# A change to a kernel

A Trainium2 kernel in raw Bass. Each change is traced through the code before it is run; then its result is given, and at the end why.

## The inputs

From the reference program:

~~~python
D_MODEL = 1024
BATCH = 1
SEQ = 512
DEPTH = 1
CHUNK = 64
EPS = 1e-6
N_BRANCH = 2
CONV_DIM = D_MODEL
CONV_WIDTH = 3
SSM_EXPAND = 2
D_SSM = SSM_EXPAND * D_MODEL
SSM_HEAD_DIM = 64
SSM_HEADS = D_SSM // SSM_HEAD_DIM
SSM_GROUPS = 8
SSM_STATE = 128
SSM_CONV_WIDTH = 4
SSM_CONV_DIM = D_SSM + 2 * SSM_GROUPS * SSM_STATE
DT_MIN = 1e-3
DT_MAX = 1e-1
D_FF = 4 * D_MODEL
N_MOD = 6
N_HEADS_A = 8
HEAD_DIM_A = 64
N_IDX_HEADS = 16
IDX_DIM = 64
TOPK_MAX = 256
N_HEADS_B = 8
QK_NOPE_DIM = 64
QK_ROPE_DIM = 32
V_DIM_B = 64
Q_LORA = 384
KV_LORA = 256
D_MIX = N_HEADS_A * HEAD_DIM_A + N_HEADS_B * V_DIM_B
D_FF_2 = 2816
ROPE_THETA = 10000.0
Q_BLOCK = 128
PROJ_SIZES = (
    N_HEADS_A * HEAD_DIM_A,
    HEAD_DIM_A,
    HEAD_DIM_A,
    N_IDX_HEADS * IDX_DIM,
    IDX_DIM,
    N_IDX_HEADS,
    Q_LORA,
    KV_LORA,
    QK_ROPE_DIM,
)
D_PROJ = sum(PROJ_SIZES)
_drawn_inputs = setup_inputs
def setup_inputs(seed=0):
    out = dict(first_inputs(seed))
    for name, value in second_inputs(seed + 1).items():
        if name != "x":
            out[name + "_2"] = value
    return out
def setup_inputs(seed=0):
    import zlib
    import numpy as np
    out = dict(_drawn_inputs(seed))
    spreads = {}
    factors = {'ssm_conv_b': 8.0,
     'd_skip': 4.972,
     'g_q_lat_2': 5.78,
     'g_kv_lat_2': 3.131,
     'g_ffn2_2': 3.033}
    for name, (base, spread) in spreads.items():
        noise = np.random.default_rng([zlib.crc32(name.encode()), seed]).standard_normal(out[name].shape)
        drawn = base * np.exp(spread * noise) if base else spread * noise
        out[name] = __import__('jax').numpy.asarray(drawn.astype(out[name].dtype))
    for name, factor in factors.items():
        out[name] = (out[name] * factor).astype(out[name].dtype)
    return out
~~~

## The kernel

This version passes the check below. Parts that the changes do not touch are left out, as marked.

~~~python
from contextlib import ExitStack
import numpy as np
import concourse.bass as bass
from concourse import mybir
T = 512
KT = 8
HEADS_A = 8
HEADS_B = 8
IDX_HEADS = 16
TOPK = 128
GROUPS = 8
HID1 = 32
HID2 = 22
PACE = [2] * 40
LATE_POOL = 3
N_POOL = 24
PAR = [("b_ada", 48), ("ln1", 8), ("ln2", 8), ("conv_w", 24), ("ssm_w", 128), ("ssm_b", 32),
       ("ssm_norm", 16), ("fnorm", 8), ("gf1", 8), ("gmix", 8), ("gq", 3), ("gkv", 2), ("gf2", 8),
       ("gfin", 8), ("dskip", 16), ("dt_bias", 1), ("a_log", 1)]
PAR_AT = {}
PAR_N = 0
for _name, _n in PAR:
    PAR_AT[_name] = PAR_N
    PAR_N += _n
def cols(start, n=128):
    return list(range(start, start + n))
def units():
    out = []
    def k8(name, cs, k0=0, n=KT):
        out.append([(name, 128 * (k0 + k), cs) for k in range(n)])
    def group(g):
        for i in range(2):
            k8("w_in", cols(7168 + 128 * (2 * g + i)))
        k8("w_in", cols(9216 + 128 * g))
        k8("w_in", cols(10240 + 128 * g))
        for i in range(2):
            k8("w_in", cols(5120 + 128 * (2 * g + i)))
# ... lines 38 to 55 left out
    for j in range(8):
        k8("w_o", cols(128 * j))
    for half in range(2):
        for i in range(16):
            k8("w_up", cols(128 * (16 * half + i)))
        for j in range(8):
            for c in range(2):
                k8("w_down", cols(128 * j), 16 * half + 8 * c)
    def ffn(gate, up, down):
        for i in range(HID2):
            k8(gate, cols(128 * i))
            k8(up, cols(128 * i))
        for j in range(8):
            for k0, n in ((0, 8), (8, 8), (16, 6)):
                k8(down, cols(128 * j), k0, n)
# ... lines 71 to 74 left out
    def halves(base, heads, start, dim, step):
        return [sum((cols(base + step * h + start + dim // 2 * n, dim // 2) for h in heads), []) for n in range(2)]
# ... lines 77 to 98 left out
class Lane:
    def __init__(self, sem):
        self.sem, self.n, self.todo = sem, 0, []
    def put(self, what, after=(), mark=True):
        waits = [a for a in after if a is not None]
        if mark:
            self.n += 1
        self.todo.append((what, waits, (self.sem, 1) if mark else None))
        return (self.sem, self.n)
    def dma(self, out, in_, slot, after=()):
        waits = [a for a in after if a is not None]
        slot.n += 16
        self.todo.append((lambda e: e.dma_start(out, in_), waits, (slot.sem, 16)))
        return (slot.sem, slot.n)
    def wait(self, *after):
        self.todo.append((None, [a for a in after if a is not None], None))
    def play(self, eng):
        had = {}
        for what, waits, signal in self.todo:
            for sem, count in waits:
                if had.get(sem, 0) < count:
                    eng.wait_ge(sem, count)
                    had[sem] = count
            if what is not None:
                i = what(eng)
                if signal is not None:
                    i.then_inc(signal[0], signal[1])
class Slot:
    def __init__(self, sem):
        self.sem, self.n = sem, 0
class Split:
    def __init__(self, hi, lo):
        self.hi, self.lo, self.ready = hi, lo, []
def program(nc, d, probe=None, upto=99):
    F, R, I32 = mybir.dt.float32, mybir.dt.float32r, mybir.dt.int32
    ALU, ACT, AX = mybir.AluOpType, mybir.ActivationFunctionType, mybir.AxisListType
    N_UNITS = d["w"].shape[0]
    WIDTH = [len(u[0][2]) for u in units()]
    SIZE = [len(u) * w for u, w in zip(units(), WIDTH)]
    ctx = ExitStack()
    with ctx:
        def sb(name, shape, dt=F):
            return ctx.enter_context(nc.sbuf_tensor(name, shape, dt))
        def sem(name):
            return ctx.enter_context(nc.semaphore(name))
        pe, act, dve, pool, sp = (Lane(sem(n)) for n in ("pe", "act", "dve", "pool", "sp"))
        par = sb("par", [128, PAR_N])
        ident = sb("ident", [128, 128])
        ones = sb("ones", [128, 128])
        small = sb("small", [128, 256])
        WORDS = 52304
        RING = 5
        UAT = WORDS - 8192
        RAT = UAT - 2048 * RING
        BASE = nc.sbuf_base
        placed = []
        UAT = WORDS - 8192
        def area(at, n, dt=F):
            assert at + n <= (WORDS if at >= RAT else RAT), (at, n)
            placed.append(nc.alloc_sbuf_tensor_at(f"a{len(placed)}", [128, n], dt, offset=BASE + 4 * at))
            return placed[-1][:, :]
        PS = ctx.enter_context(nc.psum_tensor("PS", [128, 8, 512], F))
        bank = [PS[:, b, :] for b in range(8)]
        def P(name, i, n=1):
            return par[:, PAR_AT[name] + i:PAR_AT[name] + i + n]
        def split_at(at):
            return Split(area(at, 512, R), area(at + 512, 512, R))
        U = [split_at(UAT + 1024 * k) for k in range(KT)]
        def mm(out, lhsT, rhs, start, stop, after=(), mark=False):
            return pe.put(lambda e: e.matmul(out, lhsT, rhs, start=start, stop=stop), after, mark)
        def tr(out, in_, after=(), mark=False, k=128):
            return pe.put(lambda e: e.transpose(out, in_, ident[0:k, 0:k]), after, mark)
        def acti(out, in_, func, after=(), scale=None, bias=None, accum=None):
            kw = {}
            if scale is not None:
                kw["scale"] = scale
            if bias is not None:
                kw["bias"] = bias
            if accum is not None:
                kw["accum_out"] = accum
            return act.put(lambda e: e.activation(out, in_, func, **kw), after)
        def tt(lane, out, a, b, op, after=()):
            return lane.put(lambda e: e.tensor_tensor(out, a, b, op), after)
        def ts(lane, out, a, s1, op0, after=(), s2=None, op1=None):
            if op1 is None:
                return lane.put(lambda e: e.tensor_scalar(out, a, s1, None, op0), after)
            return lane.put(lambda e: e.tensor_scalar(out, a, s1, s2, op0, op1), after)
        def stt(lane, out, a, s, b, op0, op1, after=(), accum=None):
            if accum is None:
                return lane.put(lambda e: e.scalar_tensor_tensor(out, a, s, b, op0, op1), after)
            return lane.put(lambda e: e.scalar_tensor_tensor(out, a, s, b, op0, op1, accum_out=accum),
                            after)
        def memset(lane, out, v, after=()):
            return lane.put(lambda e: e.memset(out, v), after)
        def to_split(s, src, after, free=(), lane=None):
            h = acti(s.hi, src, ACT.Copy, list(after) + list(free))
            lo = tt(lane or dve, s.lo, src, s.hi.bitcast(F), ALU.subtract, [h] + list(after) + list(free))
            s.ready = [h, lo]
            return lo
        W_RAW = [area(RAT + 2048 * i, 1024) for i in range(RING)]
        W_LO = [area(RAT + 2048 * i, 1024, R) for i in range(RING)]
        W_HI = [area(RAT + 2048 * i + 1024, 1024, R) for i in range(RING)]
        w_slot = [Slot(sem(f"w{i}")) for i in range(RING)]
        loaded, split, used = [], [], []
        n_two = [i for i, u in enumerate(units()) if u[0][0] == "w_in_2"][0]
        to_pool = {1, 3} | set(range(n_two, n_two + N_POOL))
        def load(u):
            while len(loaded) < min(u + 1, N_UNITS):
                v = len(loaded)
                i, n = v % RING, SIZE[v]
                gone = [used[v - RING]] if v >= RING else []
                loaded.append(sp.dma(W_RAW[i][:, 0:n], d["w"][v, :, 0:n], w_slot[i], gone))
        def need(u):
            while len(split) < min(u + 1, N_UNITS):
                v = len(split)
                i, n = v % RING, SIZE[v]
                h = acti(W_HI[i][:, 0:n], W_RAW[i][:, 0:n], ACT.Copy, [loaded[v]])
                lane = pool if v in to_pool else dve
                lo = tt(lane, W_LO[i][:, 0:n], W_RAW[i][:, 0:n], W_HI[i][:, 0:n].bitcast(F), ALU.subtract, [h])
                split.append([h, lo])
        def ahead():
            u = len(used)
            load(u + RING - 1)
            need({4: 6}.get(u, u + 3))
            return u
        class Gemm:
            banks = [0, 1, 2]
            turn = 0
            free = [[] for _ in range(8)]
        def next_bank():
            b = Gemm.banks[Gemm.turn % len(Gemm.banks)]
            Gemm.turn += 1
            return b
        def cell(u, blk, x, out, first, last, after, mark):
            n = WIDTH[u]
            wh, wl = (w[u % RING][:, n * blk:n * blk + n] for w in (W_HI, W_LO))
            out = out[0:n]
            mm(out, wh, x.hi, first, False, split[u][0:1] + x.ready + list(after))
            mm(out, wh, x.lo, False, False)
            return mm(out, wl, x.hi, False, last, split[u][1:], mark)
        def product(xs, b=None, first=True, last=True):
            u = ahead()
            b = next_bank() if b is None else b
            for k, x in enumerate(xs):
                start, end = first and k == 0, k == len(xs) - 1
                done = cell(u, k, x, bank[b], start, last and end, Gemm.free[b] if start else (), end)
            used.append(done)
            return b, done
        def side(n, xs, bs=None):
            u = ahead() if used else 0
            bs = bs or [next_bank() for _ in range(n)]
            got = [None] * n
            for k, x in enumerate(xs):
                for i in range(n):
                    end = k == KT - 1
                    got[i] = cell(u + i, k, x, bank[bs[i]], k == 0, end,
                                  Gemm.free[bs[i]] if k == 0 else (), end)
            used.extend(got)
            return list(zip(bs, got))
        def rsqrt(x, at, after):
            n = x.shape[-1]
            y, a, b = (small[:, at + i * n:at + (i + 1) * n] for i in range(3))
            t = ts(dve, y.bitcast(I32), x.bitcast(I32), -0.5, ALU.mult, after, 1597463007.0, ALU.add)
            for _ in range(3):
                t = tt(dve, a, y, y, ALU.mult, [t])
                t = stt(dve, b, a, -0.5, x, ALU.mult, ALU.mult, [t])
                t = stt(dve, y, b, 1.5, y, ALU.add, ALU.mult, [t])
            return y, t
        def column_sums(sq, b, after, out, free=()):
            for c in range(4):
                t = tr(bank[b][:, 128 * c:128 * c + 128], sq[:, 128 * c:128 * c + 128],
                       list(after) + list(free), mark=c == 3)
            return dve.put(lambda e: e.tensor_reduce(
                out, bank[b].rearrange("p (a n) -> p a n", a=4), AX.X, ALU.add), [t])
        def broadcast(r, b, after, free=()):
            for c in range(4):
                t = mm(bank[b][:, 128 * c:128 * c + 128], r[:, c:c + 1].broadcast_to([128, 128]), ident[:, :],
                       True, True, list(after) + list(free) + [t_ident], c == 3)
            return t
        one_off = [0]
        def once(lane, out, in_, after=()):
            one_off[0] += 1
            return lane.dma(out, in_, Slot(sem(f"in{one_off[0]}")), after)
        MOD, MODB, G1, G2, DSK, GATE1, TINY, FNG = 0, 48, 96, 104, 112, 128, 136, 200
        X = [area(19456 + 1024 * c, 1024) for c in range(4)]
        TH = [area(24592, 512), area(25104, 512)]
        SILU = area(24592, 1024)
        cB = area(29456, 1024)
        Y2 = [area(30992, 512), area(31504, 512)]
        SQ = [area(32016, 512), area(32528, 512)]
        SQ2 = area(32016, 1024)
        STAGE = [area(1024 * i, 1024) for i in range(16)]
        t_c = once(act, cB, d["c"].partition_broadcast(128))
        t_ident = once(act, ident[:, :], d["ident"])
        t_par = once(act, par[:, :], d["par"])
        t_ones = memset(pool, ones[:, :], 1.0)
        t_x = [once(sp, X[c], d["xt"][c]) for c in range(4)]
        load(0)
        t_ada = {}
        for k in range(KT):
            if k == 1:
                load(3)
            for m in (1, 0):
                t_ada[m, k] = once(sp, STAGE[2 * k + m], d["ada"][8 * m + k])
        load(4)
        def mod(m, j, w, t_w, on=None):
            acc = small[:, MOD + 8 * m + j:MOD + 8 * m + j + 1]
            if on is None:
                return stt(dve, w, w, 0.5, cB, ALU.mult, ALU.mult, [t_w, t_c2], accum=acc)
            t = tt(on, w, w, cB, ALU.mult, [t_w, t_c2])
            return acti(w, w, ACT.Copy, [t], scale=0.5, accum=acc)
        t_th = acti(SILU, cB, ACT.Tanh, [t_c], scale=0.5)
        t_c2 = stt(dve, cB, SILU, 1.0, cB, ALU.add, ALU.mult, [t_th, t_c])
        mean = small[:, TINY:TINY + 4]
        t, t1 = None, t_c2
        for c in range(4):
            if c % 2:
                t1 = stt(dve, SILU, X[c], 1.0, X[c], ALU.mult, ALU.mult, [t_x[c], t1], accum=mean[:, c:c + 1])
            else:
                t = acti(SQ2, X[c], ACT.Square, [t_x[c], t], accum=mean[:, c:c + 1])
        t = ts(dve, mean, mean, 1 / 1024, ALU.mult, [t, t1], 1e-6, ALU.add)
        r, t = rsqrt(mean, TINY + 4, [t])
        t_n = []
        for c in range(4):
            if c % 2:
                t_n.append(acti(X[c], X[c], ACT.Copy, [t], scale=r[:, c:c + 1]))
            else:
                t_n.append(ts(dve, X[c], X[c], r[:, c:c + 1], ALU.mult, [t]))
        t_sc = ts(dve, small[:, MODB + 8:MODB + 16], P("b_ada", 8, 8), 1.0, ALU.add, [t_par])
        need(0)
        t_lo, t_un, t_tr, t_g, t_sh = [], [], [], [], []
        def arriving():
            for s in range(KT + 1):
                if s < KT:
                    for c in range(4):
                        t = tr(bank[4 + s % 4][:, 128 * c:128 * c + 128], X[c][:, 128 * s:128 * s + 128],
# ... lines 335 to 338 left out
                if s > 0:
                    k = s - 1
                    un = TH[k % 2]
                    t_un.append(acti(un, bank[4 + k % 4], ACT.Identity, [t_tr[k], t_g[k], t_sh[k], t_c2] +
                                     t_lo[k - 2:k - 1] * (k > 1), scale=small[:, G1 + k:G1 + k + 1],
                                     bias=small[:, MODB + k:MODB + k + 1]))
                    t_lo.append(to_split(U[k], un, [t_un[k]], lane=pool if 0 < k < KT - 1 else dve))
                if s == 0:
                    need(1)
                if s == 1:
                    need(3)
                    t_m = [mod(m, s, STAGE[2 * s + m], t_ada[m, s]) for m in (1, 0)]
                if s < KT:
                    t_g.append(stt(dve, small[:, G1 + s:G1 + s + 1], small[:, MOD + 8 + s:MOD + 9 + s],
                                   small[:, MODB + 8 + s:MODB + 9 + s], P("ln1", s), ALU.add, ALU.mult, [t_m[0], t_sc]))
                    t_sh.append(tt(dve, small[:, MODB + s:MODB + s + 1], small[:, MOD + s:MOD + s + 1], P("b_ada", s),
                                   ALU.add, [t_m[1], t_par]))
                if s > 0:
                    yield U[s - 1]
        first = side(4, arriving(), [0, 1, 2, 3])
        need(4)
        Y = [split_at(1024 * k) for k in range(KT)]
        PC = [area(8192 + 512 * j, 512) for j in range(8)]
        PSB = [area(12288 + 512 * j, 512) for j in range(8)]
        XS = [[area(16384 + 1024 * i + 512 * n, 512) for n in range(2)] for i in range(2)]
        BT, CT = area(18432, 512), area(18944, 512)
        ABC = [area(19456 + 2048 * i, 2048).rearrange("p (h n) -> p h n", h=4) for i in range(2)]
        XP = [area(23552 + 520 * i, 520) for i in range(2)]
        Z = [area(25616 + 512 * i, 512) for i in range(2)]
        FB = area(26640, 1024).rearrange("p (i n) -> p i n", i=2)
        SO = area(27664, 768)
        XDT = [area(28432 + 512 * i, 512) for i in range(2)]
        XE = [area(29456 + 768 * i, 768) for i in range(2)]
        TMP = area(33040, 384)
        TOK = area(33424, 448).rearrange("p (a h) -> p a h", a=14)
        PAIRS = [(0, 1), (0, 2), (0, 3), (1, 2), (1, 3), (2, 3)]
        t_zero = [memset(pool, XP[i][:, 0:3], 0.0) for i in range(2)]
        t_dsk = ts(dve, small[:, DSK:DSK + 16], P("dskip", 0, 16), 0.5, ALU.mult, [t_par])
        ADA = [area(17408, 1024), area(27664, 1024)]
        ada_left = [(m, j) for m in range(2, 6) for j in range(8)]
        ada_slot = [Slot(sem(f"ada{i}")) for i in range(2)]
        ada_in, ada_sum = [], []
        def more_ada():
            if len(ada_in) < len(ada_left):
                i = len(ada_in)
                m, j = ada_left[i]
                ada_in.append(sp.dma(ADA[i % 2], d["ada"][8 * m + j], ada_slot[i % 2], ada_sum[i - 2:i - 1] if i > 1 else ()))
                if i == 0:
                    return
            if len(ada_sum) < len(ada_left):
                i = len(ada_sum)
                ada_sum.append(mod(*ada_left[i], ADA[i % 2], ada_in[i], pool if i % 2 and i < 24 else None))
        steps = {}
        def step_sizes(b, t):
            H = 32
            tmp = [area(8192 + 512 * i, 512)[0:H, :] for i in range(16)]
            x, a, u, z, z2, q, p, DT, DA, A, FX = tmp[:11]
            E = area(8192 + 512 * 11, 768)[0:H, :]
# ... lines 397 to 498 left out
        before = None
# ... lines 500 to 521 left out
        for _ in sizing:
            pass
        D, O, TT, YD, YO = 3, 4, 5, 6, 7
# ... lines 525 to 531 left out
        free = {"abc": [[], []], "fb": [], "so": [], "xdt": [[], []], "xe": [[], []], "y2": [[], []],
                "sq": [], "tmp": [], "D": [], "O": [], "T": [], "YD": [], "YO": []}
        abc_ready, fb_ready = {}, {}
        def load_abc(g):
            abc_ready[g] = sp.dma(ABC[g % 2].rearrange("p h n -> p (h n)"),
                                  d["scr"][4 * g:4 * g + 4].rearrange("h n -> (h n)").partition_broadcast(128),
                                  abc_slot[g % 2], [steps["scr"]] + free["abc"][g % 2])
        def load_fb(g):
            for r in range(2):
                src = d["scr"][32 + 4 * g + r:32 + 4 * g + 4:2].partition_broadcast(64)
                fb_ready[g] = sp.dma(FB[64 * r:64 * r + 64], src, fb_slot, [steps["scr"]] + free["fb"])
        def decay(g, r):
            e = ABC[g % 2][:, r, :].rearrange("p (a n) -> p a n", a=4)
            neg = TOK[:, 4:8, 4 * g + r].unsqueeze(2).broadcast_to([128, 4, 128])
            t1 = tt(pool, e, e, neg, ALU.subtract, [abc_ready[g], steps["tok"]])
            t2 = pool.put(lambda p: p.affine_select(e, e, [[0, 4], [1, 128]], ALU.is_ge, -1e30, base=0,
                                                    channel_multiplier=-1), [t1])
            yield
            m_ready[g, r] = acti(ABC[g % 2][:, r, :], ABC[g % 2][:, r, :], ACT.Exp, [t2])
        def scan(g):
            B, C, X = BT, CT, XS[g % 2]
# ... lines 553 to 598 left out
            for i in range(2):
                for c in range(4):
                    for r in range(2):
                        cs = slice(128 * c, 128 * c + 128)
                        t_yd = mm(bank[YD][64 * r:64 * r + 64, cs],
                                  XDT[i][:, 128 * c + 64 * r:128 * c + 64 * r + 64],
                                  ABC[g % 2][:, 2 * i + r, cs], True, True,
                                  [mr[2 * i + 1]] + free["YD"], c == 3 and r == 1)
                at = {(0, 1): 0, (0, 2): 128, (0, 3): 256, (2, 3): 384, (1, 2): 512, (1, 3): 640}
                for j in range(1, 4):
                    for s in range(j):
                        n = PAIRS.index((s, j))
                        t_yo = mm(bank[YO][:, 128 * j - 128:128 * j], XE[i][:, 128 * n:128 * n + 128],
                                  SO[:, at[s, j]:at[s, j] + 128], s == 0, s == j - 1,
                                  [xe_ready[i], t_s] + free["YO"], j == 3 and s == 2)
                free["xdt"][i], free["xe"][i] = [t_yd, xe_ready[i]], [t_yo]
                y = Y2[i]
                t1 = tt(dve, TMP, bank[YO][:, 0:384], FB[:, i, 128:512], ALU.mult, [t_yo, fb_ready[g]])
                free["YO"] = [t1]
                t2 = stt(dve, y, X[i], small[:, DSK + 2 * g + i:DSK + 2 * g + i + 1], bank[YD],
                         ALU.mult, ALU.add, [t_yd, t_dsk] + free["y2"][i])
                free["YD"] = [t2]
                t3 = tt(dve, y[:, 128:512], y[:, 128:512], TMP, ALU.add, [t1, t2])
                t4 = tt(dve, y, y, Z[i], ALU.mult, [t3, z_ready[i]])
                z_free[i] = [t4]
                y_ready.append(t4)
                s_ready.append(acti(SQ[i], y, ACT.Square, [t4] + free["sq"]))
                if i == 0:
                    yield
# ... lines 628 to 632 left out
            yield
            ss = small[:, TINY:TINY + 4]
            t6 = column_sums(SQ[1], TT, [t5], ss, free["T"])
            t7 = ts(dve, ss, ss, 1 / 256, ALU.mult, [t6], 4e-6, ALU.add)
            r, t8 = rsqrt(ss, TINY + 4, [t7])
            yield
            yield
# ... lines 640 to 643 left out
            outs = [Y[(2 * g + i) % 8] for i in range(2)]
            h = [acti(outs[i].hi, Y2[i], ACT.Copy, [t10[i]] + y_gone) for i in range(2)]
            yield
            for i in range(2):
                lo = tt(dve, outs[i].lo, Y2[i], outs[i].hi.bitcast(F), ALU.subtract, [h[i]] + y_gone)
                free["y2"][i], outs[i].ready = [lo], [h[i], lo]
        class Late:
            older, newer, scan, decay = iter(()), iter(()), iter(()), iter(())
            def before():
                next(Late.older, None)
                next(Late.newer, None)
            def after(work=iter(())):
                next(Late.newer, None)
                next(Late.decay, None)
                Late.older, Late.newer = Late.newer, work
        def group_units(g, other):
            for n in range(6):
# ... lines 661 to 677 left out
                if n >= 2:
                    Late.decay = decay(g, n - 2)
                    next(Late.decay)
                if n == 4 and g + 1 < GROUPS:
                    load_abc(g + 1)
                if n == 5:
# ... lines 684 to 686 left out
        def z_tile(k, i, b, t):
            th = TH[i]
            t1 = acti(th, bank[b], ACT.Tanh, [t] + th_free[i], scale=0.5)
            yield
            z_ready[k] = stt(dve, Z[k], th, 1.0, bank[b], ALU.add, ALU.mult, [t1] + z_free[k])
            Gemm.free[b], th_free[i] = [z_ready[k]], [z_ready[k]]
            yield
# ... lines 694 to 706 left out
        for j in range(8):
# ... lines 708 to 712 left out
            Late.before()
            t_conv.append(acti(PC[j], bank[b], ACT.Copy, [t]))
            Gemm.free[b] = [t_conv[j]]
            Late.after()
# ... lines 717 to 724 left out
        for j in range(8):
            b, t = product(Y)
            Late.before()
            t_half.append(acti(PSB[j], bank[b], ACT.Copy, [t]))
            Gemm.free[b] = [t_half[j]]
            Late.after()
# ... lines 731 to 734 left out
        GS = [area(20480 + 512 * j, 512) for j in range(8)]
        t_mod = tt(dve, small[:, MODB + 16:MODB + 48], small[:, MOD + 16:MOD + 48], P("b_ada", 16, 32),
                   ALU.add, ada_sum[-2:] + [t_par])
        t_g1 = ts(dve, small[:, GATE1:GATE1 + 8], small[:, MODB + 16:MODB + 24], 0.5, ALU.mult, [t_mod])
        t_g2 = stt(dve, small[:, G2:G2 + 8], small[:, MODB + 32:MODB + 40], 1.0, P("ln2", 0, 8),
                   ALU.add, ALU.mult, [t_mod])
        pc_ready, gs_ready = [], []
        for j in range(16):
            b, t = product(U)
            if j == 0:
                next(Late.scan, None)
            next(scanning, None)
            Late.before()
            i = j % 2
            if j < 8:
                t1 = acti(TH[i], bank[b], ACT.Tanh, [t] + th_free[i], scale=0.5)
                Gemm.free[b] = [t1]
                t2 = stt(dve, PC[j], TH[i], 1.0, PC[j], ALU.add, ALU.mult, [t1, t_conv[j]])
                th_free[i] = [t2]
                pc_ready.append(t2)
            else:
                t1 = acti(GS[j - 8], bank[b], ACT.Tanh, [t] + abc_gone, scale=0.5)
                Gemm.free[b] = [t1]
                gs_ready.append(t1)
            Late.after()
            next(scanning, None)
            if j == 6:
                abc_gone = free["abc"][0] + free["abc"][1]
        u_gone = [t]
        RES = [area(16384 + 512 * j, 512) for j in range(8)]
        gone = xs_free[0] + xs_free[1] + bc_free + abc_gone
        t_r = [once(sp, RES[j], d["x"][j], gone) for j in range(8)]
        MT = [TH[0], TH[1]]
        MX = U
        mt_free = [th_free[0], th_free[1]]
        for j in range(8):
            b, t = product(Y)
            m = MT[j % 2]
            t1 = tt(dve, m, bank[b], PSB[j], ALU.add, [t, t_half[j]] + mt_free[j % 2])
            Gemm.free[b] = [t1]
            t2 = stt(dve, m, GS[j], 1.0, m, ALU.add, ALU.mult, [t1, gs_ready[j]])
            t3 = tt(dve, m, m, PC[j], ALU.add, [t2, pc_ready[j]])
            mt_free[j % 2] = [to_split(MX[j], m, [t3], u_gone)]
        SQA = [area(26624 + 512 * i, 512) for i in range(2)]
        SQT = [area(27648 + 512 * i, 512) for i in range(2)]
        RB, RB1 = area(28672, 512), area(29184, 512)
        TM = [area(30208 + 512 * i, 512) for i in range(7)]
        HID = [split_at(1024 * i) for i in range(16)] + [split_at(20480 + 1024 * i) for i in range(6)]
        tm_free = [[] for _ in range(7)]
        sqt_free = [[], []]
        sqa_free = [[], []]
        rb_free = []
        r_ready = [None] * 8
        def squares(j, scales):
            out = []
            for n, s in enumerate(scales):
                if j == 0:
                    t = acti(SQA[n], RES[j], ACT.Square, [r_ready[j], t_fng] + sqa_free[n], scale=s)
                else:
                    i = (len(scales) * j + n) % 2
                    t = acti(SQT[i], RES[j], ACT.Square, [r_ready[j], t_fng] + sqt_free[i], scale=s)
                    t = tt(dve, SQA[n], SQA[n], SQT[i], ALU.add, [t, sq_ready[n]])
                    sqt_free[i] = [t]
                out.append(t)
            sq_ready[:] = out
        def feed(j, scale, gone):
            h = acti(U[j].hi, RES[j], ACT.Copy, [r_ready[j], t_fng, t_par] + gone, scale=scale)
            lo = stt(dve, U[j].lo, RES[j], scale, U[j].hi.bitcast(F), ALU.mult, ALU.subtract, [h] + gone)
            U[j].ready = [h, lo]
        sq_ready = [None, None]
        t_fng = tt(dve, small[:, FNG:FNG + 8], P("fnorm", 0, 8), P("gf1", 0, 8), ALU.mult, [t_par])
        def root_mean(out):
            m = small[:, TINY:TINY + 4]
            t = column_sums(SQA[0], 6, [sq_ready[0]], m, Gemm.free[6])
            sqa_free[0] = [t]
            t = ts(dve, m, m, 1 / 1024, ALU.mult, [t], 1e-6, ALU.add)
            r, t = rsqrt(m, TINY + 4, [t])
            yield
            t = broadcast(r, 7, [t], Gemm.free[7])
            t = acti(RB, bank[7], ACT.Copy, [t] + rb_free)
            Gemm.free[6], Gemm.free[7] = [t], [t]
            out.append(t)
        last = side(2, MX)
        for j in range(8):
            b, t = last[j] if j < 2 else product(MX)
            r_ready[j] = stt(dve, RES[j], bank[b], small[:, GATE1 + j:GATE1 + j + 1], RES[j], ALU.mult, ALU.add,
                             [t, t_r[j], t_g1])
            Gemm.free[b] = [r_ready[j]]
            squares(j, [1.0])
        t_wo = t
        got = []
        for _ in root_mean(got):
            pass
        for k in range(KT):
            g, sh = small[:, G2 + k:G2 + k + 1], small[:, MODB + 24 + k:MODB + 25 + k]
            xn, un = TM[k % 2], TM[2 + k % 2]
            t3 = tt(dve, xn, RES[k], RB, ALU.mult, [got[0], r_ready[k]] + tm_free[k % 2])
            t_h = acti(U[k].hi, xn, ACT.Identity, [t3, t_g2, t_wo], scale=g, bias=sh)
            t4 = ts(dve, un, xn, g, ALU.mult, [t3, t_g2] + tm_free[2 + k % 2], sh, ALU.add)
            tl = tt(pool if k % 2 else dve, U[k].lo, un, U[k].hi.bitcast(F), ALU.subtract, [t4, t_h, t_wo])
            tm_free[k % 2], tm_free[2 + k % 2] = [t_h, t4], [tl]
            U[k].ready = [t_h, tl]
        Gemm.banks = [0, 1, 2, 3, 4, 5]
        for b in range(3, 6):
            Gemm.free[b] = [t_wo]
        t_down = t_wo
        for half in range(2):
            first = side(2, U) if half == 0 else []
            for i in range(16):
                b, t = first[i] if i < len(first) else product(U)
                k = 4 + i % 2
                t1 = acti(TM[k], bank[b], ACT.Relu, [t] + tm_free[k])
                Gemm.free[b] = [t1]
                t2 = tt(dve, TM[k], TM[k], TM[k], ALU.mult, [t1])
                tm_free[k] = [to_split(HID[i], TM[k], [t2], [t_down])]
            t_up = t
            for j in range(8):
                b, _ = product(HID[0:8], last=False)
                b, t = product(HID[8:16], b, first=False)
                g = small[:, MODB + 40 + j:MODB + 41 + j]
                r_ready[j] = stt(dve, RES[j], bank[b], g, RES[j], ALU.mult, ALU.add, [t, t_mod, r_ready[j]])
                Gemm.free[b] = [r_ready[j]]
                if half == 1:
                    feed(j, small[:, FNG + j:FNG + j + 1], [t_up])
                    squares(j, [1.0, P("fnorm", j)])
            t_down = t
        def ffn(chain, got, aside, down_gone, then):
            first = side(2, U)
            next(chain)
            more = [product(U), product(U)]
            next(chain, None)
            for i in range(HID2):
                (bg, tg), (bu, tu) = (first, more)[i] if i < 2 else (product(U), product(U))
                a, th, c = (3 * (i % 2) + n for n in range(3))
                t1 = tt(dve, TM[a], bank[bg], RB, ALU.mult, [tg, got[0]] + tm_free[a])
                t2 = acti(TM[th], TM[a], ACT.Tanh, [t1] + tm_free[th], scale=0.5)
                t3 = tt(dve, TM[c], bank[bu], RB, ALU.mult, [tu, got[0]] + tm_free[c])
                Gemm.free[bg], Gemm.free[bu] = [t1], [t3]
                t4 = stt(dve, TM[a], TM[th], 1.0, TM[a], ALU.add, ALU.mult, [t2])
                t5 = tt(dve, TM[a], TM[a], TM[c], ALU.mult, [t3, t4])
                tm_free[th], tm_free[c] = [t4], [t5]
                tm_free[a] = [to_split(HID[i], TM[a], [t5], down_gone)]
                next(aside, None)
            rb_free[:] = [t3]
            t_up = tu
            for j in range(8):
                b, _ = product(HID[0:8], last=False)
                product(HID[8:16], b, first=False, last=False)
                b, t = product(HID[16:22], b, first=False)
                r_ready[j] = stt(dve, RES[j], bank[b], 0.25, RES[j], ALU.mult, ALU.add, [t, r_ready[j]])
                Gemm.free[b] = [r_ready[j]]
                then(j, t_up)
            return t
        def two_root_means(out):
            m, q = small[:, TINY:TINY + 4], small[:, TINY + 16:TINY + 20]
            t1 = column_sums(SQA[0], 6, [sq_ready[0]], m, Gemm.free[6])
            t2 = column_sums(SQA[1], 7, [sq_ready[1]], q, Gemm.free[7])
            sqa_free[0], sqa_free[1] = [t1], [t2]
            t1 = ts(dve, m, m, 1 / 1024, ALU.mult, [t1], 1e-6, ALU.add)
            r, t1 = rsqrt(m, TINY + 4, [t1])
            rr = small[:, TINY + 20:TINY + 24]
            t3 = tt(dve, rr, r, r, ALU.mult, [t1])
            t3 = stt(dve, q, q, 1 / 1024, rr, ALU.mult, ALU.mult, [t2, t3])
            t3 = ts(dve, q, q, 1e-6, ALU.add, [t3])
            r2, t3 = rsqrt(q, TINY + 24, [t3])
            t3 = tt(dve, r2, r2, r, ALU.mult, [t3, t1])
            yield
            t1 = broadcast(r, 6, [t1])
            out1.append(acti(RB1, bank[6], ACT.Copy, [t1]))
            t3 = broadcast(r2, 7, [t3, t1])
            out.append(acti(RB, bank[7], ACT.Copy, [t3]))
            Gemm.free[6], Gemm.free[7] = [out1[0]], [out[0]]
        def normed_residual():
            for j in range(8):
                r_ready[j] = stt(dve, RES[j], RES[j], P("fnorm", j), RB1, ALU.mult, ALU.mult,
                                 [out1[0], r_ready[j]] + U[j].ready)
                yield
        def then_mix(j, gone):
            feed(j, P("gmix", j), [gone])
            squares(j, [1.0])
        got, out1 = [], []
        t_down = ffn(two_root_means(got), got, normed_residual(), [t_down], then_mix)
        QI = [split_at(1024 * i) for i in range(4)]
        QI_RAW = [area(1024 * i + 512, 512) for i in range(4)]
        QA = [area(4096 + 512 * i, 512) for i in range(4)]
        KA = [area(6144 + 512 * i, 512) for i in range(2)]
        KI = [split_at(11840 + 1024 * i) for i in range(2)]
        KI_RAW = [area(12352 + 1024 * i, 512) for i in range(2)]
        B_AT, B_N = [0, 128, 384, 768], [128, 256, 384, 512]
        ACC = [area(8192 + B_AT[q], B_N[q]) for q in range(4)]
        VA = area(9472, 256).rearrange("p (a n) -> p a n", a=4)
        WI = area(9728, 64).rearrange("p (a n) -> p a n", a=4)
        COS_A, SIN_A, COS_B, SIN_B = (area(9792 + 512 * i, 512) for i in range(4))
        COS_K, SIN_K = area(31232, 512), area(31744, 512)
        CQ = [split_at(11840 + 1024 * i) for i in range(3)]
        KX = [area(14912, 512), area(15424, 512)]
        TRI = area(31744, 512)
        MX8 = area(16064, 24)
        STAT = area(16088, 64)
        CKV = [split_at(20480 + 1024 * i) for i in range(2)]
        V = [area(22528 + 512 * i, 512) for i in range(4)]
        LAT = [area(24576 + 512 * i, 512) for i in range(4)] + [area(32256, 512)]
        PB = [[area(24576 + 1024 * i + 512 * r, 512) for r in range(2)] for i in range(4)]
        TURN = [[area(at + 512 * i, 512) for i in range(4)] for at in (29184, 22528)]
        PT = [[area(29696 + 1024 * i + 512 * r, 512) for r in range(2)] for i in range(2)]
        QH_ALL, KH_ALL = (area(UAT + 4096 * i, 4096).rearrange("p (h n) -> p h n", h=8) for i in range(2))
        QH, KH = ([x[:, h, :] for h in range(8)] for x in (QH_ALL, KH_ALL))
        ATT = [split_at(11840 + 1024 * i) for i in range(4)] + [split_at(1024 * i) for i in range(4)]
        tm_all = sum(tm_free, [])
        hid_gone = [t_down] + tm_all
        t_tab = [once(sp, x, d["tab"][i], hid_gone)
                 for i, x in enumerate((COS_K, SIN_K, COS_A, SIN_A, COS_B, SIN_B))]
# ... lines 947 to 949 left out
        class Rope:
            def __init__(self, cos, sin, ready):
                self.cos, self.sin, self.ready = cos, sin, ready
                self.i = turns[0] % 2
                turns[0] += 1
                self.m = TURN[self.i]
            def x(self, src, after, lane=None):
                f = turn_free[self.i]
                self.a = [tt(lane or dve, self.m[n], src, c, ALU.mult, after + self.ready + f)
                          for n, c in ((0, self.cos), (2, self.sin))]
                return self.a
            def y(self, src, after, lane=None):
                f = turn_free[self.i]
                self.b = [tt(lane or dve, self.m[n], src, c, ALU.mult, after + self.ready + f)
                          for n, c in ((1, self.sin), (3, self.cos))]
                return self.b
            def sums(self, rows, outs, after=(), lane=None):
                m = self.m
                t = [tt(lane or dve, outs[n], m[2 * n][rows], m[2 * n + 1][rows], (ALU.subtract, ALU.add)[n],
                        self.a + self.b + list(after)) for n in range(2)]
                turn_free[self.i] = t
                return t
        got = []
        chain = root_mean(got)
        first = side(2, U)
        next(chain)
        more = [product(U)]
        next(chain, None)
        more.append(product(U))
        t_turn = [tt(pool, x, x, RB, ALU.mult, [got[0], t_tab[2 + i]]) for i, x in enumerate((COS_A, SIN_A))]
        t_kx = []
        for i, (b, t) in enumerate(first):
            t_kx.append(tt(dve, KX[i], bank[b], RB, ALU.mult, [t, got[0]] + hid_gone))
            Gemm.free[b] = [t_kx[i]]
        for i in range(2):
# ... lines 985 to 987 left out
            mt = bank[6 + i].rearrange("p (a n) -> p a n", a=4)
            t_va = acti(VA[:, :, 32 * i:32 * i + 32], mt[:, :, 64:96], ACT.Copy, [t_m] + hid_gone)
            if i == 0:
                t_wi = acti(WI, mt[:, :, 112:128], ACT.Copy, [t_m] + hid_gone, scale=2.0 ** -5)
            Gemm.free[6 + i] = [(act.sem, act.n)]
        k_turn = Rope(COS_K, SIN_K, t_tab[0:2])
# ... lines 994 to 997 left out
        for n in range(2):
            for x, at in ((KI_RAW, 32), (KA, 0)):
                for r in range(2):
                    t_k.append(acti(x[r][64 * n + 32 * r:64 * n + 32 * r + 32], KX[n][at:at + 32], ACT.Copy,
                                    [t_kr[n], t_pad]))
        def index_scores(i):
            where = {}
            for q, b in ((3, 3), (2, 5), (1, 7)):
                for r in range(2):
                    bb, at = (b + r, 0) if q > 1 else (b, 256 * r)
                    x, y = QI[i % 4], KI[r]
                    for n, (u, v) in enumerate(((x.hi, y.hi), (x.hi, y.lo), (x.lo, y.hi))):
                        t = mm(bank[bb][:, at:at + B_N[q]], u[:, 128 * q:128 * q + 128], v[:, 0:B_N[q]], n == 0, n == 2,
                               x.ready + y.ready + idx_free[q] + Gemm.free[bb], r == 1 and n == 2)
                t_pe = t
                src = PS[:, b:b + 2, 0:B_N[q]] if q > 1 else bank[b].rearrange("p (r n) -> p r n", r=2)
                dst = PSR[q]
                where[q] = acti(dst, src, ACT.Relu, [t] + relu_free[q])
                idx_free[q] = [where[q]]
            for q in (3, 2, 1):
# ... lines 1018 to 1027 left out
        PSR = {3: area(31232, 1024).rearrange("p (r n) -> p r n", r=2),
# ... lines 1029 to 1032 left out
        Gemm.banks = [0, 1, 2]
        acc_ready = {}
        waiting, qi_free = [], []
        for i in range(8):
# ... lines 1037 to 1048 left out
            if i == 1:
                for r in range(2):
                    to_split(KI[r], KI_RAW[r], t_k)
            if len(waiting) > 2:
                index_scores(waiting.pop(0))
        left = {q: TOPK // 8 for q in (1, 2, 3)}
# ... lines 1055 to 1079 left out
        def select(n):
            for _ in range(n):
                next(selecting, None)
# ... lines 1083 to 1103 left out
        def pace():
            select(paces.pop(0))
# ... lines 1106 to 1117 left out
        Gemm.banks = [0, 1, 2, 3]
        Gemm.free[3] = Gemm.free[3] + idx_free[3]
# ... lines 1120 to 1132 left out
        u_gone = [(t_in := used[-1])]
        def several(outs):
            u = ahead()
            got = []
            for b, parts in outs:
                for n, (blk, x) in enumerate(parts):
                    t = cell(u, blk, x, bank[b], n == 0, n == len(parts) - 1, Gemm.free[b] if n == 0 else (),
                             n == len(parts) - 1)
                got.append((b, t))
            used.append(t)
            return got
        def half_copy(i, out, src, after):
            if i % 2:
                return dve.put(lambda e: e.tensor_copy(out, src), after)
            return acti(out, src, ACT.Copy, after)
# ... lines 1148 to 1211 left out
        FIG = [[STAT[:, 8 + 12 * i + 4 * n:12 + 12 * i + 4 * n] for n in range(3)] for i in range(4)]
        att_gone = [t_in] + heads_in
        state = {}
        def spans(qs):
            at, out = 0, []
            for q in qs:
                out.append((q, at, at + B_N[q]))
                at += B_N[q]
            return out
# ... lines 1221 to 1306 left out
        N_STEPS = len(steps_of)
# ... lines 1308 to 1331 left out
        Gemm.banks = [0, 1, 2, 3]
# ... lines 1333 to 1344 left out
        Gemm.banks = [0, 1, 2, 3, 4, 5]
        def then_end(j, gone):
            squares(j, [1.0])
        for k in range(7):
            tm_free[k] = [t_wout]
        got = []
        ffn(root_mean(got), got, iter(()), [t_wout], then_end)
        got = []
        for _ in root_mean(got):
# ... lines 1354 to 1363 left out
        def _(e):
            pe.play(e)
        @block.scalar
        def _(e):
            act.play(e)
        @block.vector
        def _(e):
            dve.play(e)
        @block.gpsimd
        def _(e):
            pool.play(e)
        @block.sync
        def _(e):
            sp.play(e)
def rope_tables():
    pos = np.arange(T, dtype=np.float32)
    out = []
    freq = [np.float32(10000.0) ** (-np.arange(0, dim, 2, dtype=np.float32) / np.float32(dim)) for dim in (64, 32)]
    for rows in ([freq[0]] * 3 + [freq[1]] * 2, [freq[0]] * 4, [freq[1]] * 8):
        ang = (np.concatenate(rows)[:, None] * pos[None, :]).astype(np.float32)
        out += [np.cos(ang).astype(np.float32), np.sin(ang).astype(np.float32)]
    return np.stack(out)
def layout(inputs):
# ... lines 1387 to 1394 left out
    def by_tile(v):
        return v.reshape(-1, 128).T
    par = {
# ... lines 1398 to 1404 left out
        "dt_bias": np.tile(a["dt_bias"][0], 4)[:, None], "a_log": np.tile(a["a_log"][0], 4)[:, None],
# ... lines 1406 to 1416 left out
def kernel(**inputs):
# ... lines 1418 to 1422 left out
    d = {k: nc.dram_tensor("in_" + k, v.shape, f32, kind="ExternalInput").ap() for k, v in arrays.items()}
    d["scr"] = nc.dram_tensor("scr", (320, T), f32, kind="Internal").ap()
    d["out"] = nc.dram_tensor("out", (KT, 128, T), f32, kind="ExternalOutput").ap()
# ... lines 1426 to 1430 left out
~~~

## The check

Each version is built for the chip and then run in the instruction-level simulator with its race detector on. The run must end, and the outputs must be finite and agree with the reference within bounds. A version can fail by a data race, a semaphore race, a deadlock, NaN or inf, wrong values, a read of memory that it has not written, or a refusal by the build. The simulator fills memory that was never written with NaN and refuses most reads of bytes that still belong to an earlier tile.

## Change 1, to the kernel above

~~~diff
--- before.py
+++ after.py
@@ -202,6 +202,7 @@
         loaded, split, used = [], [], []
         n_two = [i for i, u in enumerate(units()) if u[0][0] == "w_in_2"][0]
         to_pool = {1, 3} | set(range(n_two, n_two + N_POOL))
+        weighed = {}
         def load(u):
             while len(loaded) < min(u + 1, N_UNITS):
                 v = len(loaded)
@@ -212,9 +213,10 @@
             while len(split) < min(u + 1, N_UNITS):
                 v = len(split)
                 i, n = v % RING, SIZE[v]
+                read = [weighed[v](W_RAW[i], loaded[v])] if v in weighed else []
                 h = acti(W_HI[i][:, 0:n], W_RAW[i][:, 0:n], ACT.Copy, [loaded[v]])
                 lane = pool if v in to_pool else dve
-                lo = tt(lane, W_LO[i][:, 0:n], W_RAW[i][:, 0:n], W_HI[i][:, 0:n].bitcast(F), ALU.subtract, [h])
+                lo = tt(lane, W_LO[i][:, 0:n], W_RAW[i][:, 0:n], W_HI[i][:, 0:n].bitcast(F), ALU.subtract, [h] + read)
                 split.append([h, lo])
         def ahead():
             u = len(used)
@@ -774,7 +776,7 @@
             Gemm.free[b] = [t1]
             t2 = stt(dve, m, GS[j], 1.0, m, ALU.add, ALU.mult, [t1, gs_ready[j]])
             t3 = tt(dve, m, m, PC[j], ALU.add, [t2, pc_ready[j]])
-            mt_free[j % 2] = [to_split(MX[j], m, [t3], u_gone)]
+            mt_free[j % 2] = [t_mt := to_split(MX[j], m, [t3], u_gone)]
         SQA = [area(26624 + 512 * i, 512) for i in range(2)]
         SQT = [area(27648 + 512 * i, 512) for i in range(2)]
         RB, RB1 = area(28672, 512), area(29184, 512)
@@ -797,10 +799,11 @@
                     sqt_free[i] = [t]
                 out.append(t)
             sq_ready[:] = out
-        def feed(j, scale, gone):
-            h = acti(U[j].hi, RES[j], ACT.Copy, [r_ready[j], t_fng, t_par] + gone, scale=scale)
-            lo = stt(dve, U[j].lo, RES[j], scale, U[j].hi.bitcast(F), ALU.mult, ALU.subtract, [h] + gone)
-            U[j].ready = [h, lo]
+        def feed(j, scale, gone, to=U):
+            x = to[j]
+            h = acti(x.hi, RES[j], ACT.Copy, [r_ready[j], t_fng, t_par] + gone, scale=scale)
+            lo = stt(dve, x.lo, RES[j], scale, x.hi.bitcast(F), ALU.mult, ALU.subtract, [h] + gone)
+            x.ready = [h, lo]
         sq_ready = [None, None]
         t_fng = tt(dve, small[:, FNG:FNG + 8], P("fnorm", 0, 8), P("gf1", 0, 8), ALU.mult, [t_par])
         def root_mean(out):
@@ -814,6 +817,24 @@
             t = acti(RB, bank[7], ACT.Copy, [t] + rb_free)
             Gemm.free[6], Gemm.free[7] = [t], [t]
             out.append(t)
+        RAW = HID[0:8]
+        WS = [area(33280 + 128 * i, 128) for i in range(2)]
+        SHU = TINY + 40
+        ws_ready = [None, None]
+        def shift_sums(i):
+            def weigh(w, t_w):
+                for k in range(KT):
+                    sh, blk = small[:, MODB + 24 + k:MODB + 25 + k], w[:, 128 * k:128 * k + 128]
+                    if k == 0:
+                        t = ts(dve, WS[i], blk, sh, ALU.mult, [t_w, t_mod] + ts_gone)
+                    else:
+                        t = stt(dve, WS[i], blk, sh, WS[i], ALU.mult, ALU.add, [t])
+                ws_ready[i] = t
+                return t
+            return weigh
+        ts_gone = [t_mt]
+        for i in range(2):
+            weighed[len(used) + 8 + i] = shift_sums(i)
         last = side(2, MX)
         for j in range(8):
             b, t = last[j] if j < 2 else product(MX)
@@ -821,30 +842,48 @@
                              [t, t_r[j], t_g1])
             Gemm.free[b] = [r_ready[j]]
             squares(j, [1.0])
+            feed(j, small[:, G2 + j:G2 + j + 1], [t_g2], RAW)
         t_wo = t
         got = []
-        for _ in root_mean(got):
-            pass
+        chain = root_mean(got)
+        def raw_tiles():
+            for k in range(KT):
+                if k in (2, 5):
+                    next(chain, None)
+                yield RAW[k]
+        early = side(2, raw_tiles())
+        for i in range(2):
+            t_ws = mm(bank[5][:, i:i + 1], WS[i], ones[:, 0:1], True, True, ws_ready + free["T"] + [t_ones], True)
+        t_ws = acti(small[:, SHU:SHU + 2], bank[5][:, 0:2], ACT.Copy, [t_ws])
+        Gemm.free[5] = [t_ws]
+        begun = []
         for k in range(KT):
             g, sh = small[:, G2 + k:G2 + k + 1], small[:, MODB + 24 + k:MODB + 25 + k]
-            xn, un = TM[k % 2], TM[2 + k % 2]
+            xn, un, lane = TM[k % 2], TM[2 + k % 2], (dve, pool)[k % 2]
             t3 = tt(dve, xn, RES[k], RB, ALU.mult, [got[0], r_ready[k]] + tm_free[k % 2])
             t_h = acti(U[k].hi, xn, ACT.Identity, [t3, t_g2, t_wo], scale=g, bias=sh)
-            t4 = ts(dve, un, xn, g, ALU.mult, [t3, t_g2] + tm_free[2 + k % 2], sh, ALU.add)
-            tl = tt(pool if k % 2 else dve, U[k].lo, un, U[k].hi.bitcast(F), ALU.subtract, [t4, t_h, t_wo])
+            t4 = ts(lane, un, xn, g, ALU.mult, [t3, t_g2] + tm_free[2 + k % 2], sh, ALU.add)
+            tl = tt(lane, U[k].lo, un, U[k].hi.bitcast(F), ALU.subtract, [t4, t_h, t_wo])
             tm_free[k % 2], tm_free[2 + k % 2] = [t_h, t4], [tl]
             U[k].ready = [t_h, tl]
+            if k in (2, 3):
+                b, t = early[k - 2]
+                begun.append(tt(dve, TM[k + 2], bank[b], RB, ALU.mult, [t, got[0]] + tm_free[k + 2]))
+                Gemm.free[b] = [begun[k - 2]]
         Gemm.banks = [0, 1, 2, 3, 4, 5]
-        for b in range(3, 6):
+        for b in range(3, 5):
             Gemm.free[b] = [t_wo]
-        t_down = t_wo
+        t_down = t_ws
         for half in range(2):
-            first = side(2, U) if half == 0 else []
+            first = early + side(2, U) if half == 0 else []
             for i in range(16):
                 b, t = first[i] if i < len(first) else product(U)
                 k = 4 + i % 2
-                t1 = acti(TM[k], bank[b], ACT.Relu, [t] + tm_free[k])
-                Gemm.free[b] = [t1]
+                if half == 0 and i < 2:
+                    t1 = acti(TM[k], TM[k], ACT.Relu, [begun[i], t_ws], bias=small[:, SHU + i:SHU + i + 1])
+                else:
+                    t1 = acti(TM[k], bank[b], ACT.Relu, [t] + tm_free[k])
+                    Gemm.free[b] = [t1]
                 t2 = tt(dve, TM[k], TM[k], TM[k], ALU.mult, [t1])
                 tm_free[k] = [to_split(HID[i], TM[k], [t2], [t_down])]
             t_up = t
~~~

### Trace

1. Hunks in order.
- `weighed = {}`: a dict from unit number to a builder function.
- `need`: calls `weighed[v]` before the split; `lo` gets `+ read`.
- MT loop: names the token `t_mt`.
- `feed`: gains `to=U`.
- New block: `RAW = HID[0:8]`, `WS` at 33280 and 33408, `SHU = TINY + 40`, `shift_sums`, and two `weighed` entries.
- w_o loop: `feed` into `RAW`. `root_mean` runs inside `side(2, raw_tiles())`. Two small matmuls go into bank 5, with a copy to `small[:, SHU:SHU+2]`.
- Normalising loop: `t4` moves to pool for odd k; `begun` writes TM[4] and TM[5].
- Bank range 3..4, `t_down = t_ws`, `first = early + side(2, U)`, and a new Relu branch.

2. Does the algebra hold? The old value was relu(W^T(RES·RB·g + sh)). RB depends only on the token, so it equals relu(RB·W^T(RES·g) + W^T sh). `RAW` holds RES·g as hi and lo. `WS[i]` is the sum over k of `sh` times block k, per partition, and the matmul with `ones[:, 0:1]` sums partitions into one value per output row. That is a `[128,1]` bias in `SHU + i`. It matches.

3. Which units get weighed? Let L be `len(used)` before `side(2, MX)`. `units()` has eight w_o units, then w_up of half 0, so L+8 and L+9 are the first two w_up units. Had they been split already? The preceding product had u = L-1 and called `need(L+2)`. `side` at u = L needs L+3; the product at j=2 needs L+5; j=5 needs L+8; j=6 needs L+9. Both are caught in time, and `ws_ready` is filled before it is read.

4. Can `W_LO` overwrite the raw weights before `weigh` reads them? `W_RAW[i]` and `W_LO[i]` share `RAT + 2048 * i`. `lo` now waits for `[h] + read`, where `read` is the last of eight chained ops, each waiting on `[t]`. The first waits for `t_w`, that is `loaded[v]`. This matters even on one engine, since the Trainium skill says that VectorE program order does not make a read-after-write safe; the waits close it. `used[v]` follows `lo` through `split[u][1:]`, so the reload comes later too.

5. Could the added DVE chain deadlock? At j=5 it waits for `loaded[L+8]`, which waits for `used[L+3]`. PE reaches that using splits and bank releases already queued. For L+9 at j=6 it is `used[L+4]`, likewise earlier. `side` at L+8 needs L+11, released by `used[L+6]`, also queued. `side(2, U)` at L+10 loads up to L+14, from `used[L+9]`, which the early group appended. No cycle.

6. WS memory: TMP is 33040..33424, TOK 33424..33872, TM[6] 33280..33792. WS spans 33280..33536, below RAT = 52304 - 8192 - 10240 = 33872, so the assertion holds. Are TMP and TOK readers done? `ts_gone = [t_mt]` is the last MX split, downstream of `product(Y)`, which waits on every Y, so the printed decay and TMP reads precede it. The printed code from here to the second-half FFN uses TM[0] to TM[5] (`3 * (i % 2) + n` at most 5), so TM[6] is not touched meanwhile.

7. `RAW` lies at 0..8192, where Y was. `feed` waits only for `r_ready[j]`, `t_fng`, `t_par` and `t_g2`. `r_ready[j]` waits for a w_o matmul, which comes after all `product(Y)` calls on PE; the Trainium skill states that matmuls complete in program order. The Y reads are finished. `small[:, G2 + j]` is covered by `t_g2`.

8. `root_mean` inside the open accumulation. `next(chain)` comes at k=2 (transposes into bank 6) and k=5 (broadcast into bank 7). The early groups sit in two of banks 0..2, so `start=True` elsewhere does not clear their bits: the Trainium skill limits the clearing to one bank and the quadrants written. The transposes wait for `sq_ready[0]`, whose w_o products precede on PE. The broadcast waits for DVE `rsqrt`, whose inputs come from the k=2 transposes. Does the generator finish? The second `next` runs to the end, appends `got[0]`, and the default `None` absorbs the stop. It is set before `begun` and `t3` use it.

9. Bank 5. Prior users were the scan's TT work; `free["T"]` is listed, and PE has since waited for all Y, which come after those reads. Two matmuls write columns 0 and 1, each with `start` and `stop`. The second clears bits, not the first's data. ACT copies after the second's mark. Partitions 0..127 and both columns are written. `Gemm.free[5] = [t_ws]` survives, since the loop now covers only 3 and 4.

10. `SHU` is columns 176 and 177. Printed scratch runs to TINY+36 = 172, and FNG starts at 200. The Relu bias reads wait for `t_ws`. Some TINY users sit in left-out lines; nothing printed conflicts.

11. Normalising loop, k=0, 1, 4, 7. For odd k, pool runs `ts` into TM[3] and then `tl`, which waits for `t4`: the ordering the Trainium skill requires between GpSimd instructions. All its operands are SBUF. `tm_free[k % 2] = [t_h, t4]` protects `xn`, `[tl]` protects `un`. U writes wait for `t_wo`, the last MX read. At k=2 and 3, `begun` reads early banks after `t` and `got[0]`, writing TM[4] and TM[5], not used by the `xn`/`un` pairs. Old SQ contents there were consumed before Y. The banks are released through `Gemm.free[b] = [begun[k - 2]]` before `side(2, U)` picks banks from six.

12. Do indices in the first half agree? `first` has four entries: i=0,1 early (L+8, L+9), i=2,3 from `side(2, U)` (L+10, L+11), then twelve products. That totals sixteen units. In half 1 `first` is empty, and the new branch is off.

13. Is `RAW` overwritten while still being read? HID[0] is written by `to_split(..., [t_down])` with `t_down = t_ws`. `t_ws` is the ACT copy after the bank-5 matmuls, which complete after all early matmuls. Both hi and lo wait for it through `free`. It also follows `t_wo`, so older releases of HID[8] on are no weaker. TM[4] in-place Relu waits for `begun[i]`; the square waits for `t1`; the next user waits for `tm_free`.

14. RES is next rewritten in the w_down loop, after PE products that follow the early group, which waited for both `feed` halves. The later `feed` calls use the default U and keep their old waits.

15. Nothing found fails. The riskiest new access is the write of HID[0] over `RAW[0]`, closed by `t_down = t_ws`; next the in-place split of the weighed weights, closed by `[h] + read`. Remaining doubt lies in left-out lines and in the builder's handling of a one-column fp32 matmul and a GpSimd `tensor_scalar`. The forecast is a pass.

Verdict before the run: it passes the check (chance of passing: 88 in 100).

### Result

The version passed the check.

## Why change 1 passed

A near version failed with a data race:

~~~text
RaceCondition: Single-core race (core 0)
WRITE(a22_71) without proper synchronization with prior op READ(a17_66) which is DVE instruction #708, but this WRITE is only synchronized with DVE instructions through #707.
[cut]
~~~

From that version to this one (the hunks that bear on the fault; 3 others are left out):

~~~diff
--- before.py
+++ after.py
@@ -214,9 +214,8 @@
                 v = len(split)
                 i, n = v % RING, SIZE[v]
-                if v in weighed:
-                    weighed[v](W_RAW[i], loaded[v])
+                read = [weighed[v](W_RAW[i], loaded[v])] if v in weighed else []
                 h = acti(W_HI[i][:, 0:n], W_RAW[i][:, 0:n], ACT.Copy, [loaded[v]])
                 lane = pool if v in to_pool else dve
-                lo = tt(lane, W_LO[i][:, 0:n], W_RAW[i][:, 0:n], W_HI[i][:, 0:n].bitcast(F), ALU.subtract, [h])
+                lo = tt(lane, W_LO[i][:, 0:n], W_RAW[i][:, 0:n], W_HI[i][:, 0:n].bitcast(F), ALU.subtract, [h] + read)
                 split.append([h, lo])
         def ahead():
@@ -832,4 +831,5 @@
                         t = stt(dve, WS[i], blk, sh, WS[i], ALU.mult, ALU.add, [t])
                 ws_ready[i] = t
+                return t
             return weigh
         ts_gone = [t_mt]
~~~

The place that could most easily have broken is the in-place split of a weighed slot: `W_RAW[i]` and `W_LO[i]` share `RAT + 2048 * i`, and the new `weigh` chain also reads the raw words. Two edits keep it right: `return t` hands back the last token of the chain, and `[h] + read` makes `lo` wait for it. `h` cannot do this, because it waits only for `loaded[v]`.

The near version dropped that token. Counting `area` calls, U takes a0 to a15, `W_RAW` a16 to a20 and `W_LO` a21 to a25, so the message's a17 is `W_RAW[1]` and a22 is `W_LO[1]`. These units are w_up, outside `to_pool`, so the writer is on DVE. Likely #708 is the eighth op of the chain: it waits for the seventh, which gives the queue "only synchronized with DVE instructions through #707", and the `lo` after it added nothing.

The deciding rule is the message's: a DVE write over bytes that an earlier DVE op reads needs a wait that covers that op, or an explicit drain. The Trainium skill measures same-engine read-after-write only. Without a weigh chain, the bytes' other reader is `h`, which `lo` awaits. What the near version does on a chip is not run.

The trace in hindsight. The forecast was right. Step 4 decided it: "`lo` now waits for `[h] + read`", with `read` the last of eight ops.

Its supporting reason is false for this pair. It says the wait matters because order "does not make a read-after-write safe"; the pair is a write after a read, which the Trainium skill does not measure. The near version's message supplies that rule. Step 11 also overstates a rule: the Trainium skill asks for a wait between two GpSimd instructions where the second reads partitions that a different core wrote, and here `ts` and `tl` cover the same 128 partitions from partition 0, so each core reads its own. The wait on `t4` is there all the same.

Step 15 ranked the write over `RAW[0]` first; the near run shows that the split was the break that did happen. Steps 6, 9 and 10 rest partly on left-out lines of scan and of TINY users. The pass settles, for the build and simulator, the doubts over a one-column fp32 matmul and a GpSimd `tensor_scalar`.

To carry over. When a change adds a reader of a buffer that is later overwritten in place, check that the overwrite waits for the last new read, even when both run on VectorE.
